# Residual trunk with mixer layers, gated linear attention and feed-forward blocks

A Trainium2 kernel in Tile, and a series of changes to it. Each change is traced through the code, then its result is given.

Activations stay in SBUF as eight `[P, T]` slices of `xall`, and most weights stream in by DMA through the three `raw` slots of `wp`. The fp32 operands of the large products are split into a high and a low F32R part by the scalar and vector engines, and the tensor engine sums three products of these parts in PSUM banks. Many weight pairs use seven half-size products instead of eight, so sums of weights and of activations are formed first and the banks are combined afterwards. Closures are filed by time with `at`, and this plan sets the order on the tensor, vector and scalar engines. The framework assigns the pool slots and adds the waits that the recorded reads and writes need.

## The inputs

The reference program's inputs, by name, type and shape:

~~~text
x: float32 [1, 512, 1024]
mix_norm: float32 [2, 1024]
ffn_norm: float32 [2, 1024]
ab_w_in: float32 [1, 1024, 2048]
pool_w: float32 [1, 4, 128, 128]
pool_b: float32 [1, 512]
pool_scale: float32 [1, 512]
sc_conv_w: float32 [1, 3, 512]
sc_conv_b: float32 [1, 512]
ab_w_out: float32 [1, 1024, 1024]
gla_w_in: float32 [1, 1024, 3088]
gla_w_g2: float32 [1, 16, 512]
gla_b_g: float32 [1, 512]
gla_norm: float32 [1, 256]
gla_w_out: float32 [1, 1024, 1024]
ffn_w_up: float32 [2, 1024, 5632]
ffn_conv_w: float32 [2, 3, 2816]
ffn_conv_b: float32 [2, 2816]
ffn_w_down: float32 [2, 2816, 1024]
final_norm: float32 [1024]
~~~

## The kernel

This version passes the check below. Parts that the changes do not touch are left out, as marked.

~~~python
from contextlib import ExitStack
import concourse.bass as bass
import concourse.tile as tile
from concourse import mybir
from concourse._compat import with_exitstack
F32 = mybir.dt.float32
F32R = mybir.dt.float32r
I32 = mybir.dt.int32
RSQRT_BITS = float(0x5F3759DF)
AF = mybir.ActivationFunctionType
ALU = mybir.AluOpType
P = 128
T = 512
D = 1024
KD = D // P
DFF = 2816
NF = DFF // P
WINDOWS = (2, 4, 8, 16)
CHUNK = 64
NCH = T // CHUNK
NTT = T // P
HEADS = 4
EPS = 1e-6
VG = 1040
RANK = 16
STACK = 96
VG_COLS = (272, 256, 256, 256)
VG_K = ((3, 3, 2), (4, 4), (4, 4), (4, 4))
WBLK = 1024
WPITCH = WBLK + 64
SKEW = 19
VG_SKEW = 48
NBIG = 48
NSIDE = 8
AHEAD = 1
H = T // 2
HK = KD // 2
QUARTER = HK * P
TILE_ORDER = (0, 4, 1, 5, 2, 6, 3, 7)
UNIT = 1.364
MM = 0.2272
PAIR = 7 * UNIT
PLAIN = 8 * UNIT
NORM = 0.46
PE_AT = {"p1": 0, "p2": 1, "p6": 3, "p5": 5, "p7": 6, "p4": 9, "p3": 11}
LEFT = {
    "p1": ("a1", 0), "p2": ("a1", 1), "p6": ("s2", 0), "p5": ("s31p", 1), "p7": ("s31p", 0), "p4": ("a2", 1),
    "p3": ("a2", 0),
}
DOWN_SEVEN = ("p1", "p2", "p6", "p5", "p7", "p3", "p4")
PE_AT_FIRST = {"p1": 0, "p2": 1, "p3": 2, "p6": 3, "p5": 4, "p7": 7, "p4": 9}
PE_AT_LAST = {"p1": 0, "p2": 1, "p6": 3, "p5": 5, "p7": 6, "p3": 7, "p4": 8}
HD = HK + 2
NPLAIN = NF - 2 * HD
DOWN_K = (5, 5)
DOWN_AT = (0, 5)
EXTRA = 2 * P
DOWN_UNIT = UNIT * HD / HK
EXTRA_AT = {"a1": (0, 0), "s31p": (0, 2), "s2": (1, 0), "a2": (1, 1)}
DOWN_LEFT = [NPLAIN + i for i in range(HK)] + [NF - 4, NF - 3]
DOWN_RIGHT = [NPLAIN + HK + i for i in range(HK)] + [NF - 2, NF - 1]
NDOWN = 6
MIXT = (12.0, 20.5, 26.0, 32.0, 38.0, 44.0)
ET = (-17.0, -13.0, -3.0, -1.7, -1.5, -0.6, 0.3, 0.4, 4.6, 6.6)
COLS = {}
_n = 0
for _name, _w in (
    ("mix0", 8), ("mix1", 8), ("ffn0", 8), ("ffn1", 8), ("fin", 8),
    ("pool_b", 4), ("pool_scale", 4), ("sc_w", 12), ("sc_b", 4),
    ("b_g", 4), ("gnorm", 2),
    ("fw0", 66), ("fw1", 66), ("fb0", 22), ("fb1", 22),
):
    COLS[_name] = _n
    _n += _w
NCOLS = _n
@with_exitstack
def trunk_kernel(ctx, tc, xT, cols, w_first, w_lead, w_ab, w_pool, w_abo, w_vg, w_qk, w_r, w_g2, w_go, w_up, w_dn, w_ds, w_de, out):
    nc = tc.nc
    V, S, G, PE = nc.vector, nc.scalar, nc.gpsimd, nc.tensor
    cp = ctx.enter_context(tc.tile_pool(name="cp", bufs=1))
    big = ctx.enter_context(tc.tile_pool(name="big", bufs=NBIG))
    wp = ctx.enter_context(tc.tile_pool(name="wp", bufs=3))
    wsp = ctx.enter_context(tc.tile_pool(name="wsp", bufs=4))
    hp = ctx.enter_context(tc.tile_pool(name="hp", bufs=2))
    sp = ctx.enter_context(tc.tile_pool(name="sp", bufs=2))
    ps = ctx.enter_context(tc.tile_pool(name="ps", bufs=8, space=bass.MemoryType.PSUM))
    def slot(dt=F32, name="s"):
        return big.tile([P, T], dt, tag="s", name=name)
    stage = {}
    def open_stage(name, bufs=NSIDE):
        if "stack" in stage:
            stage["stack"].close()
        stage["stack"] = ctx.enter_context(ExitStack())
        stage[name] = stage["stack"].enter_context(tc.tile_pool(name=name, bufs=bufs))
    def side(dt=F32, name="s"):
        return stage["side"].tile([P, T], dt, tag="s", name=name)
    open_stage("side")
    def half(name):
        return hp.tile([P, H], F32, tag="h", name=name)
    def bank(name="ps"):
        return ps.tile([P, T], F32, tag="ps", name=name)
    xall = cp.tile([P, KD * T], F32, tag="x", name="xall")
    x3 = xall.rearrange("p (k t) -> p k t", k=KD)
    x = [xall[:, k * T : (k + 1) * T] for k in range(KD)]
    xh = [cp.tile([P, T], F32R, tag=f"xh{k}", name=f"xh{k}") for k in range(KD)]
    xl = [cp.tile([P, T], F32R, tag=f"xl{k}", name=f"xl{k}") for k in range(KD)]
    colt = cp.tile([P, NCOLS], F32, tag="cols", name="colt")
    def col(name, i=0):
        c = COLS[name] + i
        return colt[:, c : c + 1]
    gains = cp.tile([P, KD], F32, tag="gains", name="gains")
    lead = []
    def lead_load(k0, k1):
        raw = wp.tile([P, WBLK], F32, tag="raw", name="raw_lead")[:, : (k1 - k0) * T]
        src = w_lead[k0 - 1 : k1 - 1].rearrange("k p n -> p k n")
        nc.sync.dma_start(raw.rearrange("p (k n) -> p k n", n=T), src)
        lead.append((raw, k0, k1))
    def x_load(k):
        nc.sync.dma_start(x[k], xT[k * P : (k + 1) * P, :])
    first = wp.tile([P, WBLK], F32, tag="raw", name="raw_lead")[:, : T + KD]
    lead.append((first[:, KD:], 0, 1))
    early = KD + 2 * P
    nc.scalar.dma_start(first[:, :early], w_first[:, :early])
    x_load(0)
    nc.sync.dma_start(first[:, early:], w_first[:, early:])
    x_load(1)
    lead_load(1, 2)
# ... lines 128 to 137 left out
    cp.tile([P, 32], F32, tag="gap", name="gap")
    ones = cp.tile([P, P], F32, tag="ones", name="ones")
    V.memset(ones, 1.0)
    ones_r = cp.tile([P, P], F32R, tag="ones_r", name="ones_r")
    V.tensor_copy(ones_r, ones)
    warm_in = sp.tile([P, 1], F32, tag="warm", name="warm_in", bufs=1)
    S.activation(warm_in, ones[:, 0:1], AF.Abs_reciprocal_sqrt)
    warm = ps.tile([P, T], F32, tag="ps", name="warm")
    def warm_up(n):
        for i in range(n):
            PE.matmul(warm[:, :P], ones, ones, start=True, stop=True)
    warm_up(8)
    eps_t = cp.tile([P, 1], F32, tag="eps", name="eps_t")
    V.memset(eps_t, EPS)
    half3 = cp.tile([P, 1], F32, tag="half3", name="half3")
    V.memset(half3, 1.5)
    ident = cp.tile([P, P], F32, tag="ident", name="ident")
    G.memset(ident, 1.0)
    G.affine_select(ident, ident, [[-1, P]], ALU.is_equal, 0.0, base=0, channel_multiplier=1)
    inv = cp.tile([P, 16], F32, tag="inv", name="inv")
    for t in range(16):
        G.memset(inv[:, t : t + 1], 1.0 / (t + 1))
    def f32(ap):
        return ap.bitcast(F32)
    def split(hi, lo, src):
        S.activation(hi, src, AF.Copy)
        V.tensor_tensor(lo, src, f32(hi), ALU.subtract)
    def down_blocks():
        yield from ((j, k0, kt) for k0, kt in zip(DOWN_AT, DOWN_K) for j in range(4))
        yield from ((j, k0, kt) for j in range(4, KD) for k0, kt in zip(DOWN_AT, DOWN_K))
# ... lines 168 to 184 left out
    NBLOCKS = sum(1 for _ in weight_order())
# ... lines 186 to 189 left out
    def fetch_steps():
# ... lines 191 to 194 left out
        raw = wp.tile([P, WBLK], F32, tag="raw", name="raw")[:, :m]
        loads.append(nc.sync.dma_start(raw, src).ins)
        parts = []
        def high():
            parts.append(wsp.tile([P, WPITCH], F32R, tag="hi", name="hi")[:, h0 : h0 + m])
            S.activation(parts[0], raw, AF.Copy)
        def low():
            parts.append(wsp.tile([P, WPITCH], F32R, tag="lo", name="lo")[:, h0 : h0 + m])
            V.tensor_tensor(parts[1], raw, f32(parts[0]), ALU.subtract)
            ready.append([t.rearrange("p (k n) -> p k n", k=kt) for t in parts])
        return high, low
    def fetch():
        high, low = fetch_steps()
        high()
        low()
    def ensure(n):
        while fetched[0] < n:
            fetch()
    def weights():
        while len(ready) <= AHEAD and fetched[0] < NBLOCKS:
            fetch()
        return ready.pop(0)
    pending = []
    done = [0]
    def after(n, fn):
        pending.append((done[0] + n, fn))
    def tick():
# ... lines 222 to 225 left out
        for p in due:
            p[1]()
    def accumulate(out, wh, wl, ah, al, first=True, last=True, step=None, cut=0, loose=False, each=None):
        n = len(ah)
        if cut:
# ... lines 231 to 250 left out
    def pre_split(k, gname):
        done = S.activation(xh[k], x[k], AF.Copy, scale=col(gname, k))
        V.scalar_tensor_tensor(xl[k], x[k], col(gname, k), f32(xh[k]), ALU.mult, ALU.subtract)
        return done.ins
# ... lines 255 to 261 left out
    def rsqrt_small(dst, ssum, n, width, between=None):
        v = sp.tile([P, n], F32, tag=f"v{n}", name="v")
        V.tensor_scalar(v, ssum, 1.0 / width, EPS, ALU.mult, ALU.add)
        y = sp.tile([P, n], F32, tag=f"y{n}", name="y")
# ... lines 266 to 268 left out
        t = sp.tile([P, n], F32, tag=f"t{n}", name="t")
# ... lines 270 to 276 left out
        def totals():
            b.append(bank("ss"))
            PE.matmul(b[0], ones_r, ah, start=True, stop=False)
            PE.matmul(b[0], ones_r, al, start=False, stop=True)
# ... lines 281 to 290 left out
    def spread_small(y, n):
# ... lines 292 to 296 left out
        return b
    def sums(acc, c0=0, n=NTT):
        b = bank("ss")
        for c in range(n):
            PE.matmul(b[:, c : c + 1], acc[:, (c0 + c) * P : (c0 + c + 1) * P], ones[:, 0:1], start=True, stop=True)
        return b
    def norm_rows(acc, first, second):
        y4 = sp.tile([P, NTT], F32, tag="y4", name="y4")
# ... lines 305 to 319 left out
    def conv3(u, wname, bname, j, nj):
        tap = conv_steps(u, wname, bname, j, nj)
        return [tap(i) for i in range(3)][0]
    def scaled(o, rs, tag):
        u = slot(name=tag)
        V.tensor_tensor(u, o, rs, ALU.mult)
        return u
    lo_t, hi_t = slice(0, H), slice(H, T)
    k1, k2 = range(HK), range(HK, KD)
    def mix_parts(i, gname, minus_gain):
        m = {}
        def scale():
            m["x"] = slot(name="xg")
            S.activation(m["x"], x[i], AF.Copy, scale=col(gname, i))
        def first_sum():
# ... lines 335 to 338 left out
            V.tensor_tensor(m["t"][0][:, lo_t], xg[:, lo_t], xg[:, hi_t], ALU.subtract)
        def sums():
            xg, x2 = m["x"], x[i + HK]
            first_sum()
            ta, tb = m["t"]
            gain, minus = col(gname, i + HK), minus_gain[:, i : i + 1]
            V.scalar_tensor_tensor(tb[:, lo_t], x2[:, hi_t], gain, ta[:, lo_t], ALU.mult, ALU.add)
            V.scalar_tensor_tensor(tb[:, hi_t], x2[:, lo_t], minus, tb[:, lo_t], ALU.mult, ALU.add)
            V.scalar_tensor_tensor(ta[:, hi_t], x2[:, hi_t], gain, xg[:, hi_t], ALU.mult, ALU.subtract)
        def high():
            m["h"] = {}
            for n in (1, 0):
                m["h"][n] = slot(F32R, "th")
                S.activation(m["h"][n], m["t"][n], AF.Copy)
        def low():
            parts = {}
            for n in (1, 0):
                lo = slot(F32R, "tl")
                V.tensor_tensor(lo, m["t"][n], f32(m["h"][n]), ALU.subtract)
                parts[n] = m["h"][n], lo
            return parts
        return scale, first_sum, sums, high, low
    def operands(mixed):
        def of_x(ks, ts):
            return [xh[k][:, ts] for k in ks], [xl[k][:, ts] for k in ks]
        def of_mix(n, ts):
            return [mixed[i][n][0][:, ts] for i in k1], [mixed[i][n][1][:, ts] for i in k1]
# ... lines 366 to 371 left out
    def at(t, fn):
        events.append((t, len(events), fn))
    planned = (mybir.EngineType.PE, mybir.EngineType.DVE, mybir.EngineType.Activation)
    tail = {}
    def run_plan():
# ... lines 377 to 385 left out
        for ins in nc.cur_bb.bb.instructions:
            if ins.engine in planned:
                tail[ins.engine] = ins
    def block(t_load, t_high, t_low):
        steps = []
        at(t_load, lambda: steps.extend(fetch_steps()))
        at(t_high, lambda: steps[0]())
        at(t_low, lambda: steps[1]())
    def seven_weights(src, base, pool, sums, behind=False, lead=None, later=0.0, begin=(26.0, 20.0, 15.4, 9.7), early=0.0):
        w = {}
        def load_sum():
            s31 = w["s31"] = stage[pool].tile([P, WBLK], F32, tag="sum", name="s31", bufs=sums)
            part = src[:, None, D : D + QUARTER].broadcast_to([P, 2, QUARTER])
            nc.sync.dma_start(s31.rearrange("p (a n) -> p a n", a=2), part)
        def add_sum():
            part = src.rearrange("p (a n) -> p a n", a=4)[:, 0:4:3, :]
            G.dma_start(w["s31"].rearrange("p (a n) -> p a n", a=2), part, accum_op=ALU.add)
        def load_left():
            w["raw", 0] = wp.tile([P, WBLK], F32, tag="raw", name="raw")
            nc.sync.dma_start(w["raw", 0], src[:, :D])
        def load_right():
            w["raw", 1] = wp.tile([P, WBLK], F32, tag="raw", name="raw")
            nc.sync.dma_start(w["raw", 1][:, QUARTER:], src[:, D + QUARTER :])
        def tiles(kind, wide):
            if wide:
                return wsp.tile([P, WPITCH], F32R, tag=kind, name=kind)[:, SKEW : SKEW + WBLK]
            tag, bufs = "s" + kind[0], 2 if pool == "up" else 1
            return stage[pool].tile([P, T + 64], F32R, tag=tag, name=tag, bufs=bufs)[:, SKEW : SKEW + T]
        def high(name, src, wide=True):
            h = tiles("hi", wide)
            S.activation(h, src(), AF.Copy)
            w[name] = (h, src)
        def low(name, wide=True):
            h, src = w[name]
            lo = tiles("lo", wide)
            V.tensor_tensor(lo, src(), f32(h), ALU.subtract)
            w[name] = (h, lo)
        def s2_sum():
            s2 = w["raw", 1][:, :QUARTER]
            V.scalar_tensor_tensor(
                s2, w["s31"][:, QUARTER:], -1.0, w["raw", 0][:, :QUARTER], ALU.mult, ALU.subtract
            )
        def s4_sum():
            s2 = w["raw", 1][:, :QUARTER]
            V.tensor_tensor(s2, w["raw", 0][:, QUARTER:], s2, ALU.subtract)
        def queued_sum():
            with tc.issue_after(loads[-1]):
                load_sum()
        at(base - begin[0], queued_sum if behind else load_sum)
        at(base - begin[1], add_sum)
        steps = (
            (lambda: high("a1", lambda: w["raw", 0])), (lambda: low("a1")), (lambda: high("s31p", lambda: w["s31"])),
            s2_sum, (lambda: high("s2", lambda: w["raw", 1][:, :QUARTER], False)), (lambda: low("s2", False)),
            s4_sum, (lambda: high("a2", lambda: w["raw", 1])), (lambda: low("s31p")), (lambda: low("a2")),
        )
        when = (-6.75, -4.35, -2.7, -2.4, -1.65, -0.95, -0.3, 1.55, 1.5, 3.3)
        if pool == "up":
            when = (*when[:7], *((2.2, 1.5, 4.4) if lead is not None else (0.4, 1.5, 3.3)))
        if pool == "dn":
            when = (-4.0, -2.9, 1.0, -2.6, -2.0, -0.7, -0.1, 4.3, 2.8, 5.6)
        if pool == "gla":
            when = (-6.75, -4.35, -2.1, -1.6, -0.9, -0.2, 0.5, 4.4, 1.5, 5.3)
        if lead is not None and lead < 2:
            when = ((-9.5, -7.6, 2.6, -8.3, -7.0, -6.0, -5.3, -4.5, 4.3, -2.6), (-3.9, -1.9, -1.2, -2.4, -1.65, -0.95, -0.3, 2.4, 1.5, 4.6))[lead]
        at(base - (18.0 if lead == 0 else begin[2]), load_left)
        at(base - (13.0 if lead == 0 else begin[3]), load_right)
        for n, (t, step) in enumerate(zip(when, steps)):
            at(base + t + ((0, 0, 1.2, 1.2, 0.6, 0.6)[lead or 0] if 3 <= n <= 6 else later if n == 0 else 0.0) - (early if n < 7 else 0.0), step)
        return w
    def extra_weights(src, base):
        e = {}
        blocks = src.rearrange("p (a n) -> p a n", a=4)
        def load():
            raw = e["raw"] = wp.tile([P, WBLK], F32, tag="raw", name="raw_e")
            nc.sync.dma_start(raw[:, : 2 * EXTRA], src[:, : 2 * EXTRA])
            e["s31"] = raw[:, 2 * EXTRA :].rearrange("p (a n) -> p a n", a=2)
            nc.sync.dma_start(e["s31"], blocks[:, 2:3, :].broadcast_to([P, 2, EXTRA]))
        def add_sum():
            G.dma_start(e["s31"], blocks[:, 0:4:3, :], accum_op=ALU.add)
        def s2_sum():
            r = e["raw"]
            V.scalar_tensor_tensor(r[:, :EXTRA], r[:, 3 * EXTRA :], -1.0, r[:, :EXTRA], ALU.mult, ALU.subtract)
            V.tensor_tensor(r[:, EXTRA : 2 * EXTRA], r[:, EXTRA : 2 * EXTRA], r[:, :EXTRA], ALU.subtract)
        def load_right():
            nc.sync.dma_start(e["raw"][:, 2 * EXTRA : 3 * EXTRA], src[:, 3 * EXTRA :])
        def part(kind, i, lo, hi):
            if (kind, i) not in e:
                e[kind, i] = wsp.tile([P, WPITCH], F32R, tag=kind, name=f"{kind}_e")[:, SKEW : SKEW + WBLK]
            return e[kind, i][:, lo:hi], e["raw"][:, lo:hi]
        def high(i, lo, hi):
            h, raw = part("hi", i, lo, hi)
            S.activation(h, raw, AF.Copy)
        def low(i, lo, hi):
            h = part("hi", i, lo, hi)[0]
            low, raw = part("lo", i, lo, hi)
            V.tensor_tensor(low, raw, f32(h), ALU.subtract)
        at(base + ET[0], load)
        at(base + ET[1], add_sum)
        at(base + ET[2], lambda: high(0, 0, WBLK))
        at(base + ET[3], lambda: low(0, 0, WBLK))
        at(base + ET[4], s2_sum)
        at(base + ET[5], lambda: high(1, 0, EXTRA))
        at(base + ET[6], lambda: low(1, 0, EXTRA))
        at(base + ET[7], load_right)
        at(base + ET[8], lambda: high(1, EXTRA, 3 * EXTRA))
        at(base + ET[9], lambda: low(1, EXTRA, 3 * EXTRA))
        return e
    def seven_product(w, b, ops, name, out, first, ts, only=None, low_last=False, extra=None):
        if out not in b:
            b[out] = bank("st" + out)
        piece, side = LEFT[name]
        ks = [slice(side * QUARTER + k * P, side * QUARTER + (k + 1) * P) for k in range(HK)]
        h, lo = [[t[:, c] for c in ks] for t in w[piece]]
        if extra:
            i, c = EXTRA_AT[piece]
            ks = [slice((c + side) * EXTRA + k * P, (c + side) * EXTRA + (k + 1) * P) for k in range(HD - HK)]
            h, lo = [x0 + [extra[e, i][:, c] for c in ks] for x0, e in ((h, "hi"), (lo, "lo"))]
        ah, al = ops[name]()
        for i in range(3) if only is None else (only,):
            wt, a = ((h, ah), (lo, ah), (h, al))[i] if low_last else ((h, ah), (h, al), (lo, ah))[i]
            for k in range(len(a)):
                PE.matmul(
                    b[out][:, ts], wt[k], a[k],
                    start=first and i == 0 and k == 0, stop=i == 2 and k == len(a) - 1,
                    skip_group_check=True,
                )
    def negated(gname, t):
        minus = sp.tile([P, HK], F32, tag="mg", name="minus_gain", bufs=1)
        at(t, lambda: V.tensor_scalar(minus, colt[:, COLS[gname] + HK : COLS[gname] + KD], -1.0, None, ALU.mult))
        return minus
    def mix_out(name, gname, acc, lead, fetched):
        mixed = [None] * HK
        tile = 3 * KD * MM
        t = start = -KD * tile
        minus = negated(gname, start)
        o, ends = {}, {}
        def part(n, ks, first, last):
            if first:
                o[n] = (bank(name), *ready.pop(0))
            out, h, lo = o[n]
            accumulate(out, h[:, ks, :], lo[:, ks, :], y_h[ks], y_l[ks], first, last, loose=True)
        for ks, first in ((slice(0, 6), True), (slice(6, KD), False)):
            for n in range(lead):
                at(t, lambda n=n, ks=ks, first=first: part(n, ks, first, not first))
                t += 3 * (ks.stop - ks.start) * MM
                ends[n] = t
        for n in range(lead, KD):
            at(t, lambda n=n: part(n, slice(0, KD), True, True))
            t += tile
            ends[n] = t
        for n in range(fetched, KD):
            t = start + n * tile
            block(t - 13.0, t - 10.0, t - 8.5)
        parts = [mix_parts(i, gname, minus) for i in range(HK)]
        sq = {}
        def outputs(n, j, e):
            def low():
                V.scalar_tensor_tensor(xl[j], x[j], col(gname, j), f32(xh[j]), ALU.mult, ALU.subtract)
            def square():
                sq[n] = acc if n == 0 else slot(name="sq")
# ... lines 546 to 548 left out
            def add_square():
                V.tensor_tensor(acc, acc, sq[2], ALU.add)
                V.tensor_tensor(acc, acc, sq[n], ALU.add)
            at(e + 0.1, lambda: V.tensor_tensor(x[j], o[n][0], x[j], ALU.add))
            at(e + 0.9, lambda: S.activation(xh[j], x[j], AF.Copy, scale=col(gname, j)))
            if j < HK:
                at(e + 1.6, parts[j][0])
# ... lines 556 to 560 left out
                def done():
                    mixed[j - HK] = split_low()
# ... lines 563 to 572 left out
    def ffn(l, acc, mixed, finish, ahead, halves_last=False):
# ... lines 574 to 581 left out
            def gelu():
                S.activation(q["a"], q["a"], AF.Gelu)
                ms[j] = q["a"]
# ... lines 585 to 588 left out
        def seven(j, base):
            b, q = {}, {}
            w = seven_weights(w_up[l, j], base, "up", 3, j <= 3, j if j < 6 else None, 0.8 if j in (6, 7) else 0.0)
            def product(*args):
                if not rhs:
                    rhs.update(operands(mixed))
                seven_product(w, b, rhs, *args)
            def keep(dst):
                S.activation(dst, b["x"][:, :H], AF.Copy)
            def keep_p1():
                q["k"] = slot(name="kk")
                keep(q["k"][:, lo_t])
            def keep_p7():
                q["k3"] = half("k3")
                keep(q["k3"])
            def u_high():
                q["u"] = slot(name="u")
                V.scalar_tensor_tensor(q["u"][:, hi_t], b["yz"][:, hi_t], -1.0, q["k3"], ALU.mult, ALU.subtract)
            def u_scaled():
                V.tensor_tensor(q["u"], q["u"], rs, ALU.mult)
# ... lines 609 to 611 left out
            ):
# ... lines 613 to 617 left out
                for i in range(3) if j == 0 and name in ("p2", "p3") else (None,):
                    wait = 1.5 * UNIT if (name, i) == ("p2", 2) else (i or 0) * UNIT / 3
                    at(t + wait, lambda a=(name, out, first, ts, i, j == 0 and name in ("p2", "p3")): product(*a))
            late = UNIT + NORM if j == 0 else 0.0
            at(base + 1.45, keep_p1)
# ... lines 623 to 628 left out
            conv_at(j, after, q)
            at(after + 10.4, lambda: V.tensor_tensor(q["k"], b["yz"], q["k"], ALU.add))
            if apart:
                hi_k = lambda: q["k"][:, hi_t]
                at(after + 10.5, lambda: V.tensor_tensor(hi_k(), b["w"][:, hi_t], hi_k(), ALU.add))
            at(after + 12.3, lambda: V.tensor_tensor(q["a"], q["k"], q["a"], ALU.mult))
        mh, ml = [], []
        def split_m():
            j = len(mh)
            pool = stage["dn"] if j < NDOWN // 2 else big
            mh.append(pool.tile([P, T], F32R, tag="s", name="mh"))
            ml.append(pool.tile([P, T], F32R, tag="s", name="ml"))
            split(mh[j], ml[j], ms[j])
        mixed_m = {}
        def mix_m(i, t):
            def low_part():
                if i % 2 == 0:
                    mixed_m["b1", i // 2] = slot(F32R, "bh"), slot(F32R, "bl")
                h, lo = [b[:, i % 2 * H : i % 2 * H + H] for b in mixed_m["b1", i // 2]]
                mixed_m["p1", i] = h, lo
                split(h, lo, ms[DOWN_LEFT[i]][:, lo_t])
            def right_part():
                h, lo = slot(F32R, "bh"), slot(F32R, "bl")
                split(h, lo, ms[DOWN_RIGHT[i]])
                mixed_m["p2", i] = h[:, lo_t], lo[:, lo_t]
                mixed_m["p3", i] = h[:, hi_t], lo[:, hi_t]
            def sums():
                m1, m2 = ms[DOWN_LEFT[i]], ms[DOWN_RIGHT[i]]
                V.tensor_tensor(m1[:, lo_t], m1[:, lo_t], m1[:, hi_t], ALU.subtract)
                V.tensor_tensor(m1[:, hi_t], m2[:, hi_t], m1[:, hi_t], ALU.subtract)
                V.tensor_tensor(m2[:, hi_t], m1[:, lo_t], m2[:, hi_t], ALU.add)
                V.tensor_tensor(m2[:, lo_t], m2[:, hi_t], m2[:, lo_t], ALU.subtract)
            def ta_part():
                h, lo = (xh[i], xl[i]) if i < HK else (slot(F32R, "eh"), slot(F32R, "el"))
                split(h, lo, ms[DOWN_LEFT[i]])
                mixed_m["p5", i] = h[:, lo_t], lo[:, lo_t]
                mixed_m["p7", i] = h[:, hi_t], lo[:, hi_t]
            def tb_part():
                h, lo = (xh[HK + i], xl[HK + i]) if i < HK else (slot(F32R, "eh"), slot(F32R, "el"))
                split(h, lo, ms[DOWN_RIGHT[i]])
                mixed_m["p6", i] = h[:, hi_t], lo[:, hi_t]
                mixed_m["p4", i] = h[:, lo_t], lo[:, lo_t]
            at(t, low_part)
            at(t + 0.4, right_part)
            at(t + 1.1, sums)
            at(t + 3.4, ta_part)
            at(t + 4.0, tb_part)
        for t, part in zip((5.9, 6.3, 7.99 * UNIT, 11.5, 12.0, 12.7, 13.4, 14.1), norm):
            at(t, part)
        def gelu_table():
            ready_in = sp.tile([P, 1], F32, tag="warm", name="warm", bufs=1)
            S.activation(ready_in, f32(ones_r)[:, 0:1], AF.Gelu)
        at(16.9, gelu_table)
        seven(0, 0.0)
        base = 5 * UNIT
        for j in range(1, NF):
            seven(j, base)
            base += PAIR + NORM * (j == 1)
        base -= PAIR
        at(base + 5.6, lambda: open_stage("dn", NDOWN))
        for t in (5.8, 6.6, 8.0, 10.3, 10.9, 13.4, 16.0, 17.2, 18.4, 19.6):
            at(base + t, split_m)
        for i in range(HD):
            mix_m(i, base + MIXT[i])
        o, late, ops = {}, {}, {}
        def down(j, k0, kt):
            h, lo = ready.pop(0)
            first = j not in o
            if j not in o:
                o[j] = bank("dn")
            accumulate(o[j], h, lo, mh[k0 : k0 + kt], ml[k0 : k0 + kt], first, k0 + kt == NPLAIN, loose=True)
        def down_half(half, k0, kt):
            if half == 0:
                late[k0] = ready.pop(0)
            h, lo = late[k0]
            ts = slice(half * H, half * H + H)
            if k0 == 0:
                o["half"] = bank("dn")
            accumulate(
                o["half"][:, :H], h, lo,
                [m[:, ts] for m in mh[k0 : k0 + kt]], [m[:, ts] for m in ml[k0 : k0 + kt]],
                k0 == 0, k0 + kt == NPLAIN, each=tick,
            )
        def down_seven(p, base):
            w = seven_weights(w_ds[l, p], base, "dn", 2)
            extra = extra_weights(w_de[l, p], base)
            b, q = {}, {}
            def product(name):
                if not ops:
                    for n in LEFT:
                        ops[n] = lambda n=n: [[mixed_m[n, i][e] for i in range(HD)] for e in range(2)]
                b["yz"] = o.get(2 * p)
                out, first, ts = {
                    "p1": ("x", True, lo_t), "p2": ("yz", False, lo_t), "p6": ("x", False, lo_t),
                    "p5": ("z", True, lo_t), "p7": ("x", False, lo_t), "p3": ("yz", False, hi_t),
                    "p4": ("x", False, lo_t),
                }[name]
                seven_product(w, b, ops, name, out, first, ts, extra=extra)
            def keep(tile, ts):
                if tile not in q:
                    q[tile] = slot(name=tile)
                S.activation(q[tile][:, ts], b["x"][:, lo_t], AF.Copy)
            def add_p5(tile):
                V.tensor_tensor(q[tile][:, hi_t], b["z"][:, lo_t], q[tile][:, hi_t], ALU.add)
            for n, name in enumerate(DOWN_SEVEN):
                at(base + n * DOWN_UNIT, lambda name=name: product(name))
            at(base + 1 * DOWN_UNIT + 0.1, lambda: keep("kk", lo_t))
            at(base + 3 * DOWN_UNIT + 0.1, lambda: keep("kk", hi_t))
            at(base + 4 * DOWN_UNIT + 0.2, lambda: add_p5("kk"))
            at(base + 5 * DOWN_UNIT + 0.1, lambda: keep("uu", hi_t))
            at(base + 5 * DOWN_UNIT + 0.6, lambda: add_p5("uu"))
            at(base + 7 * DOWN_UNIT + 0.1, lambda: keep("uu", lo_t))
            return q
        def add_x(j, out, ts=slice(0, T)):
            V.tensor_tensor(out, out, rs[:, ts], ALU.mult)
            V.tensor_tensor(x[j][:, ts], out, x[j][:, ts], ALU.add)
        def add_left(p):
            kk = parts[p]["kk"]
            V.tensor_tensor(kk, o[2 * p], kk, ALU.add)
            add_x(2 * p, kk)
        def add_right(p):
            uu = parts[p]["uu"]
            V.tensor_tensor(uu, o[2 * p + 1], uu, ALU.subtract)
            add_x(2 * p + 1, uu)
        def early_right(p):
            j = 2 * p + 1
            q = parts[p]
            V.tensor_tensor(q["uu"], q["uu"], rs, ALU.mult)
            V.tensor_tensor(x[j], x[j], q["uu"], ALU.subtract)
        t = base + 9 * UNIT
        blocks = list(down_blocks())
        parts = {}
        def plain_down(j, n=None):
            nonlocal t
            while blocks and n != 0 and (blocks[0][0] == j or (j == 0 and blocks[0][0] < 4)):
                jj, k0, kt = blocks.pop(0)
                n = n and n - 1
                first = t < base + 9.5 * UNIT
                block(t - 16.0, t - (9.3 if first else 8.0 if j == 5 else 6.0), t - (7.0 if first else 6.5 if j == 5 else 4.5))
                if halves_last and jj == KD - 1:
                    at(t, lambda a=(0, k0, kt): down_half(*a))
                    t += 1.5 * kt * MM
                else:
                    at(t, lambda a=(jj, k0, kt): down(*a))
                    t += 3 * kt * MM
        def sevens(p):
            nonlocal t
            parts[p] = down_seven(p, t)
            t += 7 * DOWN_UNIT
        def done_left(p, late=0.0):
            at(t + late + 0.3, lambda: add_left(p))
            at(t + late + 2.3, lambda: finish(2 * p))
        def done_right(p, t):
            at(t, lambda: add_right(p))
            at(t + 2.4, lambda: finish(2 * p + 1))
        plain_down(0)
        plain_down(4)
        plain_down(5)
        for p, (j, n) in enumerate(((6, 1), (6, 1), (7, 0), (7, 2))):
            sevens(p)
            done_left(p, 3.6 if n == 1 else 0.0)
            if p < HK - 1:
                done_right(p, t + 1.5 * n * NPLAIN * MM + 3.2)
            elif halves_last:
                at(t + 0.5, lambda: early_right(p))
            else:
                for i in range(KD - 2):
                    at(t + 0.5 + 1.3 * i, lambda i=i: pre_split(i, "mix1"))
            plain_down(j, n)
        if halves_last:
            at(t, lambda: add_x(KD - 1, o["half"][:, :H], lo_t))
            at(t, lambda: finish(KD - 1, 0))
            for k0, kt in zip(DOWN_AT, DOWN_K):
                at(t, lambda a=(1, k0, kt): down_half(*a))
                t += 1.5 * kt * MM
            at(t, lambda: add_x(KD - 1, o["half"][:, :H], hi_t))
            at(t, lambda: finish(KD - 1, 1))
        else:
            done_right(HK - 1, t + 0.3)
        for i in range(ahead):
            block(t - 8.0 + 2 * i, t - 6.0 + 2.5 * i, t - 4.5 + 2.5 * i)
        run_plan()
    acc = slot(name="acc")
    pus = [bank("pu") for g in range(4)]
    parts = {}
    def lead_split(n):
        raw, k0, k1 = lead[n]
        hi = wsp.tile([P, WPITCH], F32R, tag="hi", name="hi_lead")[:, : (k1 - k0) * T]
        lo = wsp.tile([P, WPITCH], F32R, tag="lo", name="lo_lead")[:, : (k1 - k0) * T]
        if n < 2:
            for c in (slice(0, 2 * P), slice(2 * P, T)):
                V.tensor_copy(hi[:, c], raw[:, c])
            for c in (slice(0, 2 * P), slice(2 * P, T)):
                V.tensor_tensor(lo[:, c], raw[:, c], f32(hi[:, c]), ALU.subtract)
        else:
            split(hi, lo, raw)
        for k in range(k0, k1):
            parts[k] = [t[:, (k - k0) * T : (k - k0 + 1) * T] for t in (hi, lo)]
    def lead_x(k):
        S.activation(xh[k], x[k], AF.Copy, scale=gains[:, k : k + 1])
        V.scalar_tensor_tensor(xl[k], x[k], gains[:, k : k + 1], f32(xh[k]), ALU.mult, ALU.subtract)
    def lead_products(k):
        for i, (w, a) in enumerate(((0, xh), (1, xh), (0, xl))):
            for g in range(4):
                PE.matmul(
# ... lines 834 to 836 left out
    with tc.manual_schedule(engines=set(planned)):
        V.tensor_copy(gains, first[:, :KD])
        lead_split(0)
        lead_x(0)
# ... lines 841 to 861 left out
        def first_norm():
            for step in norm.pop() if norm else ():
                step()
# ... lines 865 to 894 left out
    pw_raw = wp.tile([P, WBLK], F32, tag="raw", name="raw_pw")[:, : 4 * P]
# ... lines 896 to 938 left out
    def v_tile(c):
        return slot(name="vt") if c == NTT - 1 else stage["gla"].tile([P, T], F32, tag="v", name="vt", bufs=NSIDE - 2)
    vtok = [[v_tile(c) for _ in range(2)] for c in range(NTT)]
    gl = [sp.tile([P, STACK], F32, tag="gl", name="gl", bufs=4) for _ in range(NTT)]
    for c in range(NTT):
        G.memset(gl[c], 0.0)
    def vcols(c, a, n):
        return vtok[c][a // T][:, a % T : a % T + n]
    y4 = sp.tile([P, NTT], F32, tag="y4", name="y4")
    y4n = sp.tile([P, NTT], F32, tag="y4", name="y4n")
# ... lines 949 to 956 left out
    def g2_split():
        S.activation(g2, g2_raw, AF.Copy)
        V.tensor_tensor(g2[64:STACK, :], g2_raw[64:STACK, :], f32(g2[64:STACK, :]), ALU.subtract)
# ... lines 960 to 970 left out
    def gate_sizes(h):
        e = heads[h]["e"] = slot(name="e")
        S.activation(e, heads[h]["z"], AF.Abs)
    def log_gate(h):
        e = heads[h]["e"]
        S.activation(e, e, AF.Exp, scale=-1.0)
    def log_gate2(h):
        e = heads[h]["e"]
        S.activation(e, e, AF.Ln, bias=1.0)
# ... lines 980 to 994 left out
    def decays2(h):
        enb = heads[h]["enb"] = slot(name="enb")
        S.activation(enb, heads[h]["bc"], AF.Exp, scale=-1.0 / 16.0)
# ... lines 998 to 1024 left out
    def pairs(ap, odd):
        return ap.rearrange("p (a b c) -> p a b c", a=NTT, b=2)[:, :, odd, :]
    wide = [P, NTT, CHUNK]
    def last_decay(q, odd):
        return pairs(q["eb"], odd)[:, :, CHUNK - 1 : CHUNK]
# ... lines 1030 to 1039 left out
    def keys2(h):
# ... lines 1041 to 1045 left out
        dec = q["dec"] = sp.tile([P, NTT], F32, tag="dec", name="dec", bufs=4)
# ... lines 1047 to 1061 left out
    def masked(h):
        ab, att = heads[h].pop("ab"), att_t[h % 2]
        V.copy_predicated(pairs(att, 0)[:CHUNK], pairs(mask, 0)[:CHUNK], pairs(ab, 0)[:CHUNK])
        V.copy_predicated(pairs(att, 1), pairs(mask, 1), pairs(ab, 1))
    def key_rows(h):
        q = heads[h]
        q["kt"] = slot(name="kt")
        S.activation(q["kt"][:, : T - P], q.pop("tb")[:, : T - P], AF.Copy)
# ... lines 1070 to 1094 left out
    def out_norm(h, t, root=2.2):
        q = heads[h]
        small = {}
        def squares():
            two = [slot(name="ot") for _ in range(2)]
            q["ot"] = [two[p // 2][:, p % 2 * 256 : p % 2 * 256 + 256] for p in range(NTT)]
            small["s"] = sp.tile([P, NTT], F32, tag="os", name="os")
# ... lines 1102 to 1105 left out
        def mean():
            small["v"] = sp.tile([P, NTT], F32, tag="v4", name="v")
            V.tensor_scalar(small["v"], small["s"], 1.0 / 256, EPS, ALU.mult, ALU.add)
        def factor():
            r = sp.tile([P, NTT], F32, tag="t4", name="t")
            y = sp.tile([P, NTT], F32, tag="oy", name="oy")
            f = q["f"] = sp.tile([P, NTT], F32, tag="of", name="of")
# ... lines 1113 to 1118 left out
        def scale():
            for p in range(NTT):
                S.activation(q["ot"][p], q["o"][p], AF.Copy, scale=q["f"][:, p : p + 1])
# ... lines 1122 to 1131 left out
    def out_gate(h, e, t, split):
        i = 2 * h + e
        def gate():
            V.scalar_tensor_tensor(sil[i], heads[h]["yt"][e], col("gnorm", e), sil[i], ALU.mult, ALU.mult)
        def high():
            y_h[i] = slot(F32R, "yh")
            S.activation(y_h[i], sil[i], AF.Copy)
        def low():
            y_l[i] = slot(F32R, "yl")
            V.tensor_tensor(y_l[i], sil[i], f32(y_h[i]), ALU.subtract)
# ... lines 1142 to 1146 left out
        def done():
            mixed[i] = low()
# ... lines 1149 to 1153 left out
    def then(us, fn):
        nonlocal t
        at(t, fn)
        t += us
    def next_block(lead=13.0, high=8.0, low=6.6):
        block(t - lead, t - high, t - low)
    at(12.5, lambda: V.tensor_copy(mask, maskf))
# ... lines 1161 to 1191 left out
    def settle(b, out):
        b[out] = bank("st" + out)
        PE.matmul(b[out][:, : P // 2], ones, ones[:, : P // 2], start=True, stop=True, skip_group_check=True)
    def pair(src, kind, h, between=None, early=0.0, begin=(26.0, 20.0, 15.4, 9.7), calm=None):
        nonlocal t
        w = seven_weights(src[h], t, "gla", 2, begin=[b + (early if i > 1 else 0.0) for i, b in enumerate(begin)], early=early)
# ... lines 1198 to 1200 left out
        def product(name):
            if not pair_ops:
                pair_ops.update(operands(mixed))
            out, first, ts = {
                "p1": ("x", True, lo_t), "p2": ("yz", True, lo_t), "p6": ("x", False, lo_t),
                "p5": ("z", True, lo_t), "p7": ("x", False, lo_t), "p3": ("yz", False, hi_t),
                "p4": ("x", False, lo_t),
            }[name]
            seven_product(w, b, pair_ops, name, out, first, ts)
        def keep(tile, ts):
            if tile not in q:
                q[tile] = slot(name=tile)
            S.activation(q[tile][:, ts], b["x"][:, lo_t], AF.Copy)
        def add_p5(tile):
            V.tensor_tensor(q[tile][:, hi_t], b["z"][:, lo_t], q[tile][:, hi_t], ALU.add)
# ... lines 1216 to 1219 left out
        def right_done():
            heads[h]["k"] = q["k"]
        def left_scaled():
            V.tensor_tensor(q["r"], q["r"], rs, ALU.mult)
        def right_scaled():
            V.scalar_tensor_tensor(q["n"], q["n"], -1.0, rs, ALU.mult, ALU.mult)
        def silu(i, tile):
            sil[2 * h + i] = q[tile]
            S.activation(q[tile], q[tile], AF.Silu)
# ... lines 1229 to 1251 left out
    def head_keys(h, d=0.0):
        at(t + d, lambda: keys(h))
        at(t + d + 2.4, lambda: keys2(h))
    def head_scores(h):
        then(2.1, lambda: scores(h))
        at(t + 0.1, lambda: key_rows(h))
        at(t + 0.1, lambda: masked(h))
    def head_kv(h):
        then(1.3, lambda: kv(h))
        at(t + 0.1, lambda: states(h))
    def head_out(h, root=2.2):
        then(3.0, lambda: outputs(h))
        out_norm(h, t + 0.1, root)
    def head_rows(h):
        then(0.9, lambda: rows(h))
    def gates_of(h, t):
        at(t + 2.0, lambda: decays(h))
        at(t + 1.6, lambda: decays2(h))
        at(t + 5.8, lambda: decays3(h))
    def head_gates(h, d, split):
        for e in range(2):
            out_gate(h, e, t + d + 0.75 * e, split)
# ... lines 1274 to 1308 left out
    ready_in = sp.tile([P, 1], F32, tag="warm", name="warm", bufs=1)
# ... lines 1310 to 1315 left out
    def last(j, half=None):
# ... lines 1317 to 1319 left out
        if half is None:
            square_acc(j, acc)
            S.activation(x[j], x[j], AF.Copy, scale=col("fin", j))
            if j == KD - 2:
                table = sp.tile([P, 1], F32, tag="warm", name="warm", bufs=1)
# ... lines 1325 to 1329 left out
        y2 = sp.tile([P, 2], F32, tag="y2", name="y2")
        b = []
        def part(i, t):
            if not b:
                b.append(bank("ss"))
            for c in range(2):
                PE.matmul(
                    b[0][:, c : c + 1], t[:, c * P : (c + 1) * P], ones[:, 0:1],
                    start=i == 0 and c == 0, stop=i == 1, skip_group_check=True,
                )
        def root():
            y = sp.tile([P, 2], F32, tag="v2", name="y")
            t = sp.tile([P, 2], F32, tag="t2", name="t")
# ... lines 1343 to 1352 left out
            def spread():
                tokens.append(spread_small(y2, 2))
                scale_first((0, 2))
# ... lines 1356 to 1388 left out
_OUTS = [((2, D, T // 2), "float32")]
def _blocks(w, n):
    k = w.shape[0] // P
    b = w.shape[1] // n
    return w.reshape(k, P, b, n).transpose(2, 1, 0, 3).reshape(b, P, k * n)
def kernel(**inputs):
# ... lines 1395 to 1398 left out
    def chunks(v):
        return v.reshape(-1, P).T
# ... lines 1401 to 1449 left out
    for name, v in host.items():
        v = np.ascontiguousarray(v)
        arrays[f"in_{name}"] = v
        args.append(nc.dram_tensor(f"in_{name}", v.shape, mybir.dt.from_np(v.dtype), kind="ExternalInput").ap())
    for i, (shape, dtype) in enumerate(_OUTS):
        dt = mybir.dt.from_np(np.dtype(dtype))
        args.append(nc.dram_tensor(f"out_{i}", shape, dt, kind="ExternalOutput").ap())
# ... lines 1457 to 1462 left out
~~~

## The check

Each version is built for the chip and then run in the instruction-level simulator with its race detector on. The run must end, and the outputs must be finite and agree with the reference within bounds. A version can fail by a data race (a PSUM bank conflict among them), a semaphore race, a deadlock, NaN or inf, wrong values, a read of memory that it has not written, or a refusal by the build. The simulator fills memory that was never written with NaN and refuses most reads of bytes that still belong to an earlier tile. Tile gives a tile its slot at its first write; tiles of one tag take their slots in the order in which the code first writes them, while other ready work may be reordered; a deadlock over slots is found when the kernel is built.

## Change 1, to the kernel above

~~~diff
--- before.py
+++ after.py
@@ -60,8 +60,7 @@
 DOWN_LEFT = [NPLAIN + i for i in range(HK)] + [NF - 4, NF - 3]
 DOWN_RIGHT = [NPLAIN + HK + i for i in range(HK)] + [NF - 2, NF - 1]
 NDOWN = 6
-MIXT = (12.0, 20.5, 26.0, 32.0, 38.0, 44.0)
-ET = (-17.0, -13.0, -3.0, -1.7, -1.5, -0.6, 0.3, 0.4, 4.6, 6.6)
+MIXT = (12.0, 19.0, 26.0, 32.0, 38.0, 44.0)
 COLS = {}
 _n = 0
 for _name, _w in (
@@ -462,33 +461,24 @@
             nc.sync.dma_start(e["s31"], blocks[:, 2:3, :].broadcast_to([P, 2, EXTRA]))
         def add_sum():
             G.dma_start(e["s31"], blocks[:, 0:4:3, :], accum_op=ALU.add)
-        def s2_sum():
+        def sums():
             r = e["raw"]
             V.scalar_tensor_tensor(r[:, :EXTRA], r[:, 3 * EXTRA :], -1.0, r[:, :EXTRA], ALU.mult, ALU.subtract)
             V.tensor_tensor(r[:, EXTRA : 2 * EXTRA], r[:, EXTRA : 2 * EXTRA], r[:, :EXTRA], ALU.subtract)
-        def load_right():
-            nc.sync.dma_start(e["raw"][:, 2 * EXTRA : 3 * EXTRA], src[:, 3 * EXTRA :])
-        def part(kind, i, lo, hi):
-            if (kind, i) not in e:
-                e[kind, i] = wsp.tile([P, WPITCH], F32R, tag=kind, name=f"{kind}_e")[:, SKEW : SKEW + WBLK]
-            return e[kind, i][:, lo:hi], e["raw"][:, lo:hi]
-        def high(i, lo, hi):
-            h, raw = part("hi", i, lo, hi)
-            S.activation(h, raw, AF.Copy)
-        def low(i, lo, hi):
-            h = part("hi", i, lo, hi)[0]
-            low, raw = part("lo", i, lo, hi)
-            V.tensor_tensor(low, raw, f32(h), ALU.subtract)
-        at(base + ET[0], load)
-        at(base + ET[1], add_sum)
-        at(base + ET[2], lambda: high(0, 0, WBLK))
-        at(base + ET[3], lambda: low(0, 0, WBLK))
-        at(base + ET[4], s2_sum)
-        at(base + ET[5], lambda: high(1, 0, EXTRA))
-        at(base + ET[6], lambda: low(1, 0, EXTRA))
-        at(base + ET[7], load_right)
-        at(base + ET[8], lambda: high(1, EXTRA, 3 * EXTRA))
-        at(base + ET[9], lambda: low(1, EXTRA, 3 * EXTRA))
+            nc.sync.dma_start(r[:, 2 * EXTRA : 3 * EXTRA], src[:, 3 * EXTRA :])
+        def high(i, wide):
+            e["hi", i] = wsp.tile([P, WPITCH], F32R, tag="hi", name="hi_e")[:, SKEW : SKEW + wide]
+            S.activation(e["hi", i], e["raw"][:, :wide], AF.Copy)
+        def low(i, wide):
+            e["lo", i] = wsp.tile([P, WPITCH], F32R, tag="lo", name="lo_e")[:, SKEW : SKEW + wide]
+            V.tensor_tensor(e["lo", i], e["raw"][:, :wide], f32(e["hi", i]), ALU.subtract)
+        at(base - 14.0, load)
+        at(base - 9.0, add_sum)
+        at(base - 3.0, lambda: high(0, WBLK))
+        at(base - 1.7, lambda: low(0, WBLK))
+        at(base - 1.5, sums)
+        at(base + 0.9, lambda: high(1, 3 * EXTRA))
+        at(base + 2.2, lambda: low(1, 3 * EXTRA))
         return e
     def seven_product(w, b, ops, name, out, first, ts, only=None, low_last=False, extra=None):
         if out not in b:
@@ -686,10 +676,10 @@
             base += PAIR + NORM * (j == 1)
         base -= PAIR
         at(base + 5.6, lambda: open_stage("dn", NDOWN))
-        for t in (5.8, 6.6, 8.0, 10.3, 10.9, 13.4, 16.0, 17.2, 18.4, 19.6):
+        for t in (5.8, 6.6, 8.0, 10.3, 10.9, 11.5, 14.5, 15.2, 16.4, 17.6, 18.3, 19.0):
             at(base + t, split_m)
         for i in range(HD):
-            mix_m(i, base + MIXT[i])
+            mix_m(i, base + 20.5 + 6.2 * i)
         o, late, ops = {}, {}, {}
         def down(j, k0, kt):
             h, lo = ready.pop(0)
@@ -713,6 +703,7 @@
             w = seven_weights(w_ds[l, p], base, "dn", 2)
             extra = extra_weights(w_de[l, p], base)
             b, q = {}, {}
+            x_t, z_t = (lo_t, hi_t) if p % 2 == 0 else (hi_t, lo_t)
             def product(name):
                 if not ops:
                     for n in LEFT:
@@ -764,7 +755,7 @@
                 jj, k0, kt = blocks.pop(0)
                 n = n and n - 1
                 first = t < base + 9.5 * UNIT
-                block(t - 16.0, t - (9.3 if first else 8.0 if j == 5 else 6.0), t - (7.0 if first else 6.5 if j == 5 else 4.5))
+                block(t - 16.0, t - (9.3 if first else 6.0), t - (7.0 if first else 4.5))
                 if halves_last and jj == KD - 1:
                     at(t, lambda a=(0, k0, kt): down_half(*a))
                     t += 1.5 * kt * MM
~~~

The change folds `s2_sum` and `load_right` of `extra_weights` into one `sums`, retimes the extra loads and splits, calls `split_m` twelve times instead of ten and moves `mix_m` later. Two things are to be checked: whether `big` has slots for every `mh` and `ml` in first-write order, and whether the DMA in `sums` overwrites `e["raw"]` only after `low(0)` and before `high(1)` read it.

`split_m` takes `mh[0]` to `mh[2]` from the six buffers of "dn"; later pairs come from the 48 slots of `big`. `down` reads `mh[k0 : k0 + kt]` with `DOWN_AT = (0, 5)` and `DOWN_K = (5, 5)`, so seven pairs, 14 slots, stay. Pairs eleven and twelve are read by nothing beyond their own `split`. At `base + 19.0` twelve `ms` tiles and these nine pairs make 30. `mix_m` ends with 18 `bh`/`bl`, 8 `eh`/`el` and two `ms`: 42 with the 14. Both counts stay under 48.

`high(0, WBLK)` and `low(0, WBLK)`, at `base - 3.0` and `base - 1.7`, read all 1024 columns of `e["raw"]`. The DMA in `sums`, traced at `base - 1.5`, writes columns 512 to 767, so it waits for both reads. `high(1, 3 * EXTRA)`, traced at `base + 0.9`, reads columns 0 to 767 and waits for that DMA.

A seven's three `raw` tiles fill `wp` exactly. The next `raw` load waits for `s4_sum` at `base - 0.1`, whose inputs lie in tiles already placed.

Verdict: it passes the check.

Result: the version passed the check.

## Change 2, on top of change 1

~~~diff
--- before.py
+++ after.py
@@ -60,7 +60,6 @@
 DOWN_LEFT = [NPLAIN + i for i in range(HK)] + [NF - 4, NF - 3]
 DOWN_RIGHT = [NPLAIN + HK + i for i in range(HK)] + [NF - 2, NF - 1]
 NDOWN = 6
-MIXT = (12.0, 19.0, 26.0, 32.0, 38.0, 44.0)
 COLS = {}
 _n = 0
 for _name, _w in (
@@ -441,7 +440,7 @@
         if pool == "up":
             when = (*when[:7], *((2.2, 1.5, 4.4) if lead is not None else (0.4, 1.5, 3.3)))
         if pool == "dn":
-            when = (-4.0, -2.9, 1.0, -2.6, -2.0, -0.7, -0.1, 4.3, 2.8, 5.6)
+            when = (-4.0, -2.9, 0.6, -2.6, -2.0, -0.7, -0.1, 4.3, 1.9, 6.3)
         if pool == "gla":
             when = (-6.75, -4.35, -2.1, -1.6, -0.9, -0.2, 0.5, 4.4, 1.5, 5.3)
         if lead is not None and lead < 2:
@@ -455,30 +454,35 @@
         e = {}
         blocks = src.rearrange("p (a n) -> p a n", a=4)
         def load():
-            raw = e["raw"] = wp.tile([P, WBLK], F32, tag="raw", name="raw_e")
-            nc.sync.dma_start(raw[:, : 2 * EXTRA], src[:, : 2 * EXTRA])
-            e["s31"] = raw[:, 2 * EXTRA :].rearrange("p (a n) -> p a n", a=2)
+            e["raw", 0] = wp.tile([P, WBLK], F32, tag="raw", name="raw_e")
+            nc.sync.dma_start(e["raw", 0][:, : 2 * EXTRA], src[:, : 2 * EXTRA])
+            e["s31"] = e["raw", 0][:, 2 * EXTRA :].rearrange("p (a n) -> p a n", a=2)
             nc.sync.dma_start(e["s31"], blocks[:, 2:3, :].broadcast_to([P, 2, EXTRA]))
+        def load_right():
+            e["raw", 1] = wp.tile([P, WBLK], F32, tag="raw", name="raw_e")[:, : 3 * EXTRA]
+            nc.sync.dma_start(e["raw", 1][:, 2 * EXTRA :], src[:, 3 * EXTRA :])
         def add_sum():
             G.dma_start(e["s31"], blocks[:, 0:4:3, :], accum_op=ALU.add)
         def sums():
-            r = e["raw"]
-            V.scalar_tensor_tensor(r[:, :EXTRA], r[:, 3 * EXTRA :], -1.0, r[:, :EXTRA], ALU.mult, ALU.subtract)
-            V.tensor_tensor(r[:, EXTRA : 2 * EXTRA], r[:, EXTRA : 2 * EXTRA], r[:, :EXTRA], ALU.subtract)
-            nc.sync.dma_start(r[:, 2 * EXTRA : 3 * EXTRA], src[:, 3 * EXTRA :])
-        def high(i, wide):
+            r, left = e["raw", 1], e["raw", 0]
+            V.scalar_tensor_tensor(r[:, :EXTRA], left[:, 3 * EXTRA :], -1.0, left[:, :EXTRA], ALU.mult, ALU.subtract)
+            V.tensor_tensor(r[:, EXTRA : 2 * EXTRA], left[:, EXTRA : 2 * EXTRA], r[:, :EXTRA], ALU.subtract)
+        def high(i):
+            wide = e["raw", i].shape[1]
             e["hi", i] = wsp.tile([P, WPITCH], F32R, tag="hi", name="hi_e")[:, SKEW : SKEW + wide]
-            S.activation(e["hi", i], e["raw"][:, :wide], AF.Copy)
-        def low(i, wide):
+            S.activation(e["hi", i], e["raw", i], AF.Copy)
+        def low(i):
+            wide = e["raw", i].shape[1]
             e["lo", i] = wsp.tile([P, WPITCH], F32R, tag="lo", name="lo_e")[:, SKEW : SKEW + wide]
-            V.tensor_tensor(e["lo", i], e["raw"][:, :wide], f32(e["hi", i]), ALU.subtract)
+            V.tensor_tensor(e["lo", i], e["raw", i], f32(e["hi", i]), ALU.subtract)
         at(base - 14.0, load)
-        at(base - 9.0, add_sum)
-        at(base - 3.0, lambda: high(0, WBLK))
-        at(base - 1.7, lambda: low(0, WBLK))
-        at(base - 1.5, sums)
-        at(base + 0.9, lambda: high(1, 3 * EXTRA))
-        at(base + 2.2, lambda: low(1, 3 * EXTRA))
+        at(base - 10.0, add_sum)
+        at(base - 8.0, load_right)
+        at(base - 4.5, sums)
+        at(base - 3.0, lambda: high(0))
+        at(base - 1.7, lambda: low(0))
+        at(base - 1.2, lambda: high(1))
+        at(base + 0.3, lambda: low(1))
         return e
     def seven_product(w, b, ops, name, out, first, ts, only=None, low_last=False, extra=None):
         if out not in b:
@@ -709,18 +713,20 @@
                     for n in LEFT:
                         ops[n] = lambda n=n: [[mixed_m[n, i][e] for i in range(HD)] for e in range(2)]
                 b["yz"] = o.get(2 * p)
+                if "xz" not in b:
+                    b["xz"] = o["xz"] = o.get("xz") or bank("stxz")
                 out, first, ts = {
-                    "p1": ("x", True, lo_t), "p2": ("yz", False, lo_t), "p6": ("x", False, lo_t),
-                    "p5": ("z", True, lo_t), "p7": ("x", False, lo_t), "p3": ("yz", False, hi_t),
-                    "p4": ("x", False, lo_t),
+                    "p1": ("xz", True, x_t), "p2": ("yz", False, lo_t), "p6": ("xz", False, x_t),
+                    "p5": ("xz", True, z_t), "p7": ("xz", False, x_t), "p3": ("yz", False, hi_t),
+                    "p4": ("xz", False, x_t),
                 }[name]
                 seven_product(w, b, ops, name, out, first, ts, extra=extra)
             def keep(tile, ts):
                 if tile not in q:
                     q[tile] = slot(name=tile)
-                S.activation(q[tile][:, ts], b["x"][:, lo_t], AF.Copy)
+                S.activation(q[tile][:, ts], b["xz"][:, x_t], AF.Copy)
             def add_p5(tile):
-                V.tensor_tensor(q[tile][:, hi_t], b["z"][:, lo_t], q[tile][:, hi_t], ALU.add)
+                V.tensor_tensor(q[tile][:, hi_t], b["xz"][:, z_t], q[tile][:, hi_t], ALU.add)
             for n, name in enumerate(DOWN_SEVEN):
                 at(base + n * DOWN_UNIT, lambda name=name: product(name))
             at(base + 1 * DOWN_UNIT + 0.1, lambda: keep("kk", lo_t))
@@ -773,13 +779,13 @@
             at(t, lambda: add_right(p))
             at(t + 2.4, lambda: finish(2 * p + 1))
         plain_down(0)
-        plain_down(4)
-        plain_down(5)
-        for p, (j, n) in enumerate(((6, 1), (6, 1), (7, 0), (7, 2))):
+        for j in range(4, KD - 1):
+            plain_down(j)
+        for p, (j, n) in enumerate(((7, 0), (7, 0), (7, 0), (7, 2))):
             sevens(p)
-            done_left(p, 3.6 if n == 1 else 0.0)
+            done_left(p)
             if p < HK - 1:
-                done_right(p, t + 1.5 * n * NPLAIN * MM + 3.2)
+                done_right(p, t + 3.2)
             elif halves_last:
                 at(t + 0.5, lambda: early_right(p))
             else:
~~~

The change merges the `x` and `z` banks of `down_seven` into `xz`, gives `extra_weights` a second `raw` tile with `sums` at `base - 4.5`, and retimes the "dn" weight steps. Two things are to be checked: whether `p7` and `p4` accumulate onto `x_t` after `p5` starts in that bank, and whether `e["raw", 1]` gets a `wp` slot without waiting on a release that follows `sums`.

`DOWN_SEVEN` runs `p1`, `p6`, `p5`, `p7`, `p4` in that order on `xz`, one bank of 512 fp32 columns. `p5` has first set to True in `z_t`. The Trainium skill's PSUM page says such a matmul clears the written-bits of the whole 2 KiB bank, so `p7` overwrites `x_t` and `p4` adds only to `p7`. `uu` then lacks the sum of `p1` and `p6`. This fault shows only in a run.

A seven first-writes `w["raw", 0]`, `e["raw", 0]`, `w["raw", 1]` and `e["raw", 1]`, in that order, with three slots in `wp`. `sums` at `base - 4.5` writes the fourth. The other three are last read by `s4_sum` at `base - 0.1`, `low(0)` at `base - 1.7` and `low("a2")` at `base + 6.3`.

All three readers follow `sums` on the vector engine's FIFO queue. `sums` waits for a slot, every slot waits for a reader, and every reader waits behind `sums`. `s31` tiles held by later steps then block the third seven's load. The build finds this before any product runs.

Verdict: it deadlocks.

Result: the version deadlocked.

~~~text
DeadlockException: Deadlock detected!
Tile s31_4609 (needed by I-4610, InstDMACopy from kernel.py::397) is waiting for a slot of tag 'sum' of pool 'dn' (bufs=2); all of that tag's slots are held by s31_4331, s31_4455.
Tile raw_e_4493 (needed by I-4494, InstDMACopy from kernel.py::463) is waiting for a slot of tag 'raw' of pool 'wp' (bufs=3); all of that tag's slots are held by raw_4418, raw_4483, raw_e_4430.
If the tiles on a line above must be live at the same time, raise bufs= for their tag or give some of them another tag.
  line 1454, in kernel: with tile.TileContext(nc) as tc:
~~~

## Change 3, on top of change 1

~~~diff
--- before.py
+++ after.py
@@ -60,7 +60,6 @@
 DOWN_LEFT = [NPLAIN + i for i in range(HK)] + [NF - 4, NF - 3]
 DOWN_RIGHT = [NPLAIN + HK + i for i in range(HK)] + [NF - 2, NF - 1]
 NDOWN = 6
-MIXT = (12.0, 19.0, 26.0, 32.0, 38.0, 44.0)
 COLS = {}
 _n = 0
 for _name, _w in (
@@ -709,18 +708,20 @@
                     for n in LEFT:
                         ops[n] = lambda n=n: [[mixed_m[n, i][e] for i in range(HD)] for e in range(2)]
                 b["yz"] = o.get(2 * p)
+                if "xz" not in b:
+                    b["xz"] = o["xz"] = o.get("xz") or bank("stxz")
                 out, first, ts = {
-                    "p1": ("x", True, lo_t), "p2": ("yz", False, lo_t), "p6": ("x", False, lo_t),
-                    "p5": ("z", True, lo_t), "p7": ("x", False, lo_t), "p3": ("yz", False, hi_t),
-                    "p4": ("x", False, lo_t),
+                    "p1": ("xz", True, x_t), "p2": ("yz", False, lo_t), "p6": ("xz", False, x_t),
+                    "p5": ("xz", True, z_t), "p7": ("xz", False, x_t), "p3": ("yz", False, hi_t),
+                    "p4": ("xz", False, x_t),
                 }[name]
                 seven_product(w, b, ops, name, out, first, ts, extra=extra)
             def keep(tile, ts):
                 if tile not in q:
                     q[tile] = slot(name=tile)
-                S.activation(q[tile][:, ts], b["x"][:, lo_t], AF.Copy)
+                S.activation(q[tile][:, ts], b["xz"][:, x_t], AF.Copy)
             def add_p5(tile):
-                V.tensor_tensor(q[tile][:, hi_t], b["z"][:, lo_t], q[tile][:, hi_t], ALU.add)
+                V.tensor_tensor(q[tile][:, hi_t], b["xz"][:, z_t], q[tile][:, hi_t], ALU.add)
             for n, name in enumerate(DOWN_SEVEN):
                 at(base + n * DOWN_UNIT, lambda name=name: product(name))
             at(base + 1 * DOWN_UNIT + 0.1, lambda: keep("kk", lo_t))
@@ -773,13 +774,13 @@
             at(t, lambda: add_right(p))
             at(t + 2.4, lambda: finish(2 * p + 1))
         plain_down(0)
-        plain_down(4)
-        plain_down(5)
-        for p, (j, n) in enumerate(((6, 1), (6, 1), (7, 0), (7, 2))):
+        for j in range(4, KD - 1):
+            plain_down(j)
+        for p, (j, n) in enumerate(((7, 0), (7, 0), (7, 0), (7, 2))):
             sevens(p)
-            done_left(p, 3.6 if n == 1 else 0.0)
+            done_left(p)
             if p < HK - 1:
-                done_right(p, t + 1.5 * n * NPLAIN * MM + 3.2)
+                done_right(p, t + 3.2)
             elif halves_last:
                 at(t + 0.5, lambda: early_right(p))
             else:
~~~

The change puts the `x` and `z` sums of `down_seven` into two halves of one shared bank, `xz`, swapped for odd `p`, and moves column 6's plain blocks ahead of all sevens. Two things are to be checked: whether `p1` of the next seven leaves intact the half that `keep("uu", lo_t)` still reads, and whether `x_t` keeps its written-bits for `p7` when `p5` starts `z_t`.

For even `p`, `x_t` is `lo_t`; for odd `p` it is `hi_t`. The next seven's `p1`, at `base + 7 * DOWN_UNIT`, therefore writes the half that was `z_t`, last read by `add_p5("uu")` at `5 * DOWN_UNIT + 0.6`. `keep("uu", lo_t)` reads the other half, and a starting matmul clears bits, not data. That half is intact.

`DOWN_SEVEN` puts `p5` after `p1` and `p6` and before `p7`. `seven_product` sets `start` on the first matmul of `p5`, which writes `z_t` on all 128 partitions. The Trainium skill's PSUM page gives the cleared region as the whole 2 KiB bank on the written quadrants, and `xz` is exactly that bank, so the bits of `x_t` go too.

The first of `p7`'s 18 matmuls has `start` False, finds clear bits and overwrites `p1` + `p6`; the other 17 add. `uu` becomes `p7` + `p5` in its right half and `p7` + `p4` in its left, both without `p1` + `p6`. `add_right` and `early_right` carry this into `x[2 * p + 1]`.

Verdict: it gives wrong values.

Result: the version gave wrong values.

~~~text
output 0 (1, 512, 1024): relative error 1.027e+00 (under 2e-2 is asked for); farthest at (0, 373, 507): -9.834418296813965 for 5.790560245513916
~~~

## Change 4, on top of change 1

~~~diff
--- before.py
+++ after.py
@@ -676,10 +676,10 @@
             base += PAIR + NORM * (j == 1)
         base -= PAIR
         at(base + 5.6, lambda: open_stage("dn", NDOWN))
-        for t in (5.8, 6.6, 8.0, 10.3, 10.9, 11.5, 14.5, 15.2, 16.4, 17.6, 18.3, 19.0):
+        for t in (5.8, 6.6, 8.0, 10.3, 10.9, 13.8, 16.4, 18.0, 19.5, 21.0):
             at(base + t, split_m)
         for i in range(HD):
-            mix_m(i, base + 20.5 + 6.2 * i)
+            mix_m(i, base + MIXT[i])
         o, late, ops = {}, {}, {}
         def down(j, k0, kt):
             h, lo = ready.pop(0)
~~~

The change cuts the `split_m` calls from twelve to ten at new times and starts each `mix_m` at its `MIXT` entry instead of at `base + 20.5 + 6.2 * i`. Two things are to be checked: whether `big` can supply `mh`, `ml`, `bh` and `bl` in the new first-write order, and whether each `ms` tile has its final product before `split_m` or `mix_m` reads it.

Ten `split_m` calls leave three pairs in "dn" and seven, 14 slots, in `big`; the first five keep their times. By `base + 12.4` there are 16 unsplit `ms`, 4 `mh`/`ml` and 4 `bh`/`bl`, or 24. At `base + 21.0` there are 11 `ms`, 14 `mh`/`ml` and 6 `bh`/`bl`, or 31. The last `mix_m` holds 14 + 18 `bh`/`bl` + 8 `eh`/`el` + 2 `ms`, or 42. All are under 48.

`ms[21]` has the tightest gap: `right_part` reads it at `base + 44.4`, where `base` is its own seven's start. The kernel above, which passes, reads it at the same time behind the same `seven`; against that kernel only `mix_m(1)` moves earlier, by 1.5. From `seven(2, ...)` on, sevens start 9.548 apart, so `ms[20]` is read 47.9 after its start, `ms[15]` 76.7 and `ms[9]` 135.6.

`down` needs `mh[0:5]` at `base + 12.28`, after the fifth call at `base + 10.9`. It needs `mh[5:10]` after four blocks of 3.408, at `base + 25.91`, and the tenth call is at `base + 21.0`. Every slice is complete.

Verdict: it passes the check.

Result: the version passed the check.
